# A change to a kernel

A Trainium2 kernel in raw Bass. Each change is traced through the code before it is run; then its result is given, and at the end why.

## The inputs

From the reference program:

~~~python
D_MODEL = 1024
BATCH = 1
SEQ = 512
DEPTH = 2
GRID_W = 64
CTX_LEN = 256
N_AB = (DEPTH + 1) // 2
N_C = DEPTH // 2
A_HEADS = 8
A_KV_HEADS = 2
A_HEAD_DIM = 64
A_WIDTH = A_HEADS * A_HEAD_DIM
A_KV_WIDTH = A_KV_HEADS * A_HEAD_DIM
WINDOW = 128
Q_BLOCK = WINDOW
ROPE_BASE = 10000.0
B_WIDTH = D_MODEL // 2
CONV_W = 3
AB_IN_WIDTH = 2 * A_WIDTH + 2 * A_KV_WIDTH + 4 * B_WIDTH
AB_OUT_WIDTH = A_WIDTH + B_WIDTH
C_HEADS = 8
C_KEY_DIM = 128
C_VAL_DIM = D_MODEL // C_HEADS
C_F_WIDTH = C_HEADS * C_KEY_DIM
C_I_WIDTH = C_HEADS * C_VAL_DIM
C_IN_WIDTH = 3 * C_F_WIDTH + 2 * C_I_WIDTH
CHUNK = 32
DEEPNORM_ALPHA = (2 * DEPTH) ** 0.25
DEEPNORM_BETA = (8 * DEPTH) ** -0.25
LN_EPS = 1e-5
RMS_EPS = 1e-6
N_EVEN = (DEPTH + 1) // 2
N_ODD = DEPTH // 2
HEAD_DIM = 64
ATT_HEADS = D_MODEL // (2 * HEAD_DIM)
ATT_WIDTH = ATT_HEADS * HEAD_DIM
ROPE_DIM = HEAD_DIM // 4
ROPE_THETA = 500000.0
DILATED_BRANCHES = ((128, 1), (512, 4), (2048, 16))
ATT_BLOCK = 128
NEG_INF = -1e30
def setup_inputs(seed=0):
    out = dict(first_inputs(seed))
    for name, value in second_inputs(seed + 1).items():
        if name != "x":
            out[name + "_2"] = value
    return out
def setup_inputs(seed=0):
    import zlib
    import numpy as np
    out = dict(_drawn_inputs(seed))
    spreads = {}
    factors = {'ctx': 3.771,
     'sink_ab': 64.0,
     'gnorm_c': 6.724,
     's5_a_re_2': 200.0,
     'rg_conv_b_2': 3.287,
     'rg_b_r_2': 62.602,
     'rg_b_i_2': 26.327,
     's5_a_im_2': 30.32,
     's5_log_dt_2': 36.08,
     's5_b_re_2': 42.248,
     's5_b_im_2': 40.176,
     's5_c_re_2': 41.632,
     's5_c_im_2': 40.872}
    for name, (base, spread) in spreads.items():
        noise = np.random.default_rng([zlib.crc32(name.encode()), seed]).standard_normal(out[name].shape)
        drawn = base * np.exp(spread * noise) if base else spread * noise
        out[name] = __import__('jax').numpy.asarray(drawn.astype(out[name].dtype))
    for name, factor in factors.items():
        out[name] = (out[name] * factor).astype(out[name].dtype)
    return out
~~~

## The kernel

This version passes the check below. Parts that the changes do not touch are left out, as marked.

~~~python
from contextlib import ExitStack
import numpy as np
import concourse.bass as bass
from concourse import mybir
F32 = mybir.dt.float32
U32 = mybir.dt.uint32
I32 = mybir.dt.int32
ALU = mybir.AluOpType
ACT = mybir.ActivationFunctionType
AX = mybir.AxisListType
P = 128
D = 1024
KD = D // P
L = 512
LC = 256
TL = L // P
TC = LC // P
LT = L + LC
HEADS = 8
DH = 64
AW = HEADS * DH
# ... lines 22 to 27 left out
WC = 256
WSLOTS = 3
HH = 2
LEVELS = (64, 32, 16, 8, 4, 2, 1)
# ... lines 32 to 40 stand in the diff
        at += n
    return out, at
def make_tables():
    lay, width = table_layout()
    t = np.zeros((P, width), np.float32)
    def put(name, a):
        t[:, lay[name][0]:lay[name][1]] = a
# ... lines 48 to 54 stand in the diff
    for qt in range(TL):
        q = qt * P + i[:, None]
        k = np.arange((qt + 1) * P)[None, :]
# ... lines 58 to 88 left out
    c0 = lay["cols"][0]
# ... lines 90 to 97 left out
def program(nc, a, out, stop=99):
    lay, tw = table_layout()
    ctx = ExitStack()
    with ctx:
        sems = {}
        def sem(name):
            if name not in sems:
                sems[name] = ctx.enter_context(nc.semaphore(name))
            return sems[name]
# ... lines 107 to 113 left out
        def view(at, *dims, name="part"):
            made_views[0] += 1
            t = nc.alloc_sbuf_tensor_at(f"{name}{made_views[0]}", [P, *dims], F32, offset=base + 4 * at)
            return t[(slice(None),) * (1 + len(dims))]
        TAB = view(take_words(tw), tw, name="tables")
        def tab(name, lo=0, hi=None):
            s, e = lay[name]
            return TAB[:, s + lo:(e if hi is None else s + hi)]
        IDENT, ONES = tab("ident"), tab("ones")
        VEC = view(take_words(256), 256, name="vectors")
        MOD = view(take_words(96), 2, 24, 2, name="mods")
        SM = view(take_words(512), 512, name="small")
        bc_at = take_words(2 * D)
# ... lines 127 to 129 left out
        x_at = take_words(6 * D)
        X = view(x_at, 6, D, name="resid")
        ht_at = take_words(KD * LT)
        HT = view(ht_at, KD, LT, name="acts")
        wr_at = take_words(WSLOTS * KD * WC)
        WR = view(wr_at, WSLOTS, KD, WC, name="weights_raw")
        hi_at = take_words(2 * KD * WC)
# ... lines 137 to 139 left out
        obank = [ctx.enter_context(nc.psum_tensor(f"obank{i}", [P, 512], F32)) for i in range(2)]
# ... lines 141 to 147 stand in the diff
        released = []
        w = work
        AQ = view(w, 4, LT, name="a_q")
        AKV = view(w + 3072, 2, LT, name="a_kv")
        AY = view(w + 4608, KD, LT, name="a_y")
        AGA, AGB = AY[:, 0:4, :], AY[:, 4:8, :]
        AU = view(w + 10752, 4, LT + 4, name="a_u")
        AVT = view(w + 13840, 6, P, name="a_v")
        APB = view(w + 14608, 2, 640, name="a_probs")
# ... lines 157 to 169 stand in the diff
        two_of = lambda flat, at, step: flat[:, at:at + 2 * step].rearrange("p (x t) -> p x t", x=2)
        HK, HP = [[two_of(flat, 0, LT) for flat in both] for both in (hk, hp)]
        HK_SIDES = [[two_of(flat, 0, LT + h)[:, :, 0:L] for h in LEVELS] for flat in hk]
        HP_REFS = [[two_of(flat, h - 1, LT + 1)[:, :, 0:L - h:2 * h] for h in LEVELS] for flat in hp]
        HW = [view(w + 12288 + 1024 * b, HH, L, name="h_w") for b in range(2)]
# ... lines 175 to 185 stand in the diff
        assert w + 20480 <= 53100, free
        STEPS = [(hb, j) for hb in range(HEADS // HH) for j in range(HH)]
        LAST = len(STEPS) - 1
        G_UNITS = [("g", c, part) for c in range(4) for part in range(2)]
        products = {}
        def c_slots(st):
            hb, j = STEPS[st]
            units = [("z", st + 1, part) for part in range(3)] if st + 1 < len(STEPS) else []
            if hb + 1 < HEADS // HH:
                units += [("iq"[j == 0], hb + 1, part) for part in range(2 if j == 0 else 3)]
            else:
# ... lines 197 to 203 stand in the diff
            return [halves[at[i]:at[i + 1]] for i in range(8)]
# ... lines 205 to 251 left out
        def parts(name, at, *dims):
            return nc.alloc_sbuf_tensor_at(name, [P, *dims], mybir.dt.float32r, offset=base + 4 * at)
        W_HI = parts("weights_hi", hi_at, 2, KD, WC)
# ... lines 255 to 260 stand in the diff
        OWN_HI = {"y10.0": Y1_HI[0], "y10.1": Y1_HI[1], "y11.0": Y1_HI[2], "y11.1": Y1_HI[1]}
        E_HI, E_LO = parts("e_out_hi", w + 11264, KD, L), parts("e_out_lo", w + 16384, KD, L)
        EW_HI = parts("e_weights_hi", ht_at + 4096, KD, WC)
        R_HI, R_LO = parts("r_out_hi", w + 16416, KD, L), parts("r_out_lo", w, KD, L)
# ... lines 265 to 267 left out
        HALVES = ((0, 6), (6, KF // 2))
# ... lines 269 to 274 left out
        splits = []
# ... lines 276 to 282 left out
        def wide(v):
            return v.rearrange("p k (h n) -> p (k h n)", h=1).rearrange("p (k n) -> p k n", k=4)
# ... lines 285 to 287 left out
        split_chunks = []
# ... lines 289 to 306 left out
        def read_of(label):
            _, e, k = units[label]
            return emptied[e], k
        def product_filled(unit):
            return sem("products_filled"), products[unit] + 1
        def product_emptied(unit):
            return sem("products_emptied"), products[unit] + 1
# ... lines 314 to 332 left out
        V_D, V_RCW, V_RCB, V_BR, V_BI, V_LAM = 128, 132, 164, 172, 180, 188
# ... lines 334 to 345 left out
        def cols(wap, c0, n=WC, k0=0, kt=KD):
# ... lines 347 to 364 left out
        for unit in Y_UNITS[:-3]:
# ... lines 366 to 378 left out
        for u, unit in enumerate(a_woven):
# ... lines 380 to 432 left out
        def _(pe):
            def take(label, engine):
# ... lines 435 to 438 left out
                by_engine[engine] += 1
# ... lines 440 to 452 stand in the diff
                last.then_inc(wused, 1)
                released.append((wused, 1 + sum(x is wused for x, _ in released)))
            def gemm_f(name, wt, c0, n, ctx_on, eng, lat_on=True, pieces=None, lhs=None, rhs=HT):
                wv = chunk(pieces or cols(wt, c0, n))
# ... lines 457 to 473 left out
            def split_chunk(name, pieces, kt=KD, by="a"):
                chunk(pieces, kt)
# ... lines 476 to 487 stand in the diff
                    pe.wait_ge(sem("w_lo_v"), by_v)
                else:
                    pe.wait_ge(sem("w_lo"), len(splits) - by_v)
                return w_hi, w_lo
# ... lines 492 to 497 left out
            def out_wide(name, wt, yh, yl, tiles_ready=None, rows_ready=None, before=None, c0=0):
                for c in range(c0, 2):
                    pair = []
                    for ci in range(2):
                        rows = wt[ci * 512:(ci + 1) * 512, c * 512:(c + 1) * 512].rearrange("(k p) n -> p k n", p=P)
                        hi, lo = (wide(v) for v in split_chunk(f"{name}{c}.{ci}", [(None, 4, rows)], KD))
                        by_rows = rows_ready and c == 0
                        for t, ks in ([(t, (k,)) for k in range(4) for t in range(TL)] if by_rows else
# ... lines 506 to 514 left out
                            o, ts = pair[t // 2][:, t % 2 * 512:(t % 2 + 1) * 512], slice(t * P, (t + 1) * P)
# ... lines 516 to 630 left out
            def mod_next(s):
                if s:
                    mod_turn(*MODS[s - 1])
                mod_rows(*MODS[s])
# ... lines 635 to 682 left out
            pe.wait_ge(sem("tables_in"), 16)
# ... lines 684 to 706 left out
            pe.wait_ge(sem("tables_in"), 32)
# ... lines 708 to 744 left out
            def between(unit):
# ... lines 746 to 763 left out
                ms = slice(m * P, (m + 1) * P)
# ... lines 765 to 776 left out
            for c in range(4):
                hi, lo = split_chunk(f"yc0.{c}", head_rows(c))
# ... lines 779 to 785 left out
            for t in range(TL):
                pe.wait_ge(sem("x1_ready"), t + 1)
# ... lines 788 to 793 left out
            pe.wait_ge(*read_of("h1.2"))
            pe.wait_ge(*read_of("h1.3"))
            wc = a["w_in_c"][0]
            C_COLS = {"q": 0, "i": 3072, "g": 4096}
            def c_pieces(kind, key):
                if kind == "z":
                    return [(d * P, P, wc[:, 1024 * (1 + d) + key * P:1024 * (1 + d) + (key + 1) * P]
# ... lines 801 to 841 stand in the diff
                W = HW[(7 * st + i) % 2]
                for c in range(TL):
                    cs = slice(c * P, (c + 1) * P)
# ... lines 845 to 851 left out
            def inside(st, whole):
                hb, j = STEPS[st]
                I_ = HI[hb % 2]
                pe.wait_ge(*read_of(f"lv{st}.6"))
# ... lines 856 to 862 left out
            def s5_rows():
# ... lines 864 to 866 left out
                pe.transpose(ps[:, 0:64], SROW[0:64, :], IDENT[0:64, 0:64]).then_inc(filled, 1)
            def turn_heads(hb, ps):
                pe.wait_ge(sem("c_y"), hb + 1)
# ... lines 870 to 876 stand in the diff
            for t in (4, 5):
# ... lines 878 to 892 stand in the diff
                Q_, I_ = HQ[q], HI[q]
                slots = c_slots(st)
                def between(i):
                    for kind, key, part, half in slots[i]:
# ... lines 897 to 907 left out
                    gate_row(1, 0)
# ... lines 909 to 915 stand in the diff
                    for j in js:
# ... lines 917 to 921 left out
                pe.wait_ge(*product_emptied(("q", hb, 1)))
# ... lines 923 to 1155 left out
            for nm, wt in (("r", a["rg_w_r_2"][0]), ("i", a["rg_w_i_2"][0])):
                wv = chunk([(0, WC, wt.rearrange("h (k p) j -> p (h k) j", p=P))])
# ... lines 1158 to 1168 left out
            out_wide("om", a["od_w_out_2"][0], R_HI, lambda y, ts: R_LO[:, y, ts], rows_ready=lambda y: (sem("rg_out_lo"), y + 1))
# ... lines 1170 to 1173 left out
        def _(sp):
            sp.dma_start(TAB[:, 0:TAB_FIRST], a["tables"][:, 0:TAB_FIRST]).then_inc(sem("tables_in"), 16)
            for c0, rows, n in ROWS:
                r = c0 % P
                sp.dma_start(VR[r:r + n, c0 // P, :], rows).then_inc(sem("rows_in"), 16)
            sp.dma_start(X[:, 0:TL, :], a["x"][0].rearrange("(t p) n -> p t n", p=P)).then_inc(sem("x_in"), 16)
# ... lines 1180 to 1195 stand in the diff
            link = ch_.link
            def pair(label, dst, c, ctx_, func=ACT.Copy):
                n, t0 = (LC, L) if ctx_ else (L, 0)
# ... lines 1199 to 1201 left out
            def hi_upto(name):
                while made["a"] <= split_no[name]:
                    i = made["a"]
                    made["a"] += 1
                    slot, kt, w_hi, loaded, count_, by, done, _ = splits[i]
# ... lines 1207 to 1247 left out
            def mod_next(s):
                if s:
                    mod_columns(*MODS[s - 1])
                mod_row_copy(*MODS[s])
# ... lines 1252 to 1374 left out
            def take_product(unit):
                kind, k, part = unit
                act.wait_ge(*product_filled(unit))
                ps = product_bank(unit)
                two = ps[:, :].rearrange("p (t c) -> p t c", t=2)
                if kind == "z" and part < 2:
                    ins = act.activation(HZ[k % 2][:, part, 0:L], ps[:, 0:L], ACT.Copy)
                elif kind == "z":
                    ins = act.activation(HZ[k % 2][:, :, L:LT], two, ACT.Copy)
                elif kind == "q":
                    ins = act.activation(HQ[k % 2][:, part, :], ps[:, 0:L], ACT.Silu)
                elif kind == "i":
                    ins = act.activation(HI[k % 2][:, 2 * part:2 * part + 2, :], two, ACT.Copy)
                else:
                    if unit == G_UNITS[0]:
                        act.wait_ge(sem("hg_w"), 7 * (LAST - 1))
# ... lines 1391 to 1396 stand in the diff
                act.activation(t[:, :, :], t[:, :, :], ACT.Exp, scale=-1.0).then_inc(sem("hg_small"), 1)
# ... lines 1398 to 1402 left out
            def keys(st):
                if st >= 2:
                    act.wait_ge(sem("hg_w"), 7 * (st - 1))
                act.wait_ge(*product_emptied(("z", st, 2)))
                act.activation(HK[st % 2][:, :, :], HZ[st % 2][:, :, :], ACT.Sigmoid, scale=-1.0).then_inc(sem("hg_k"), 1)
            def state_factors(st):
                b = st % 2
                act.wait_ge(sem("hg_sums"), st + 1)
                act.activation(DEC[b], DEC[b], ACT.Exp)
                act.activation(HZ[b][:, 1, :], HP[b][:, 1, :], ACT.Exp)
                act.wait_ge(sem("hg_k"), st + 1)
                for c in range(TL + TC):
                    cs = slice(c * P, (c + 1) * P)
                    act.activation(HZ[b][:, 0, cs], HP[b][:, 0, cs], ACT.Exp, scale=-1.0, bias=PL[b][:, 0, c:c + 1])
                for c in range(TL):
                    cs = slice(c * P, (c + 1) * P)
                    act.activation(HT_[b][:, 1, cs], HP[b][:, 1, cs], ACT.Exp, scale=-1.0, bias=PL[b][:, 1, c:c + 1])
                act.activation(HT_[b][:, 0, 0:L], HP[b][:, 0, 0:L], ACT.Exp).then_inc(sem("hg_exps"), 1)
# ... lines 1421 to 1423 left out
            def root(hbs, n):
                ms = SM[:, 160:192].rearrange("p (t h) -> p t h", t=TL)[:, :, HH * hbs.start:HH * hbs.stop]
                act.wait_ge(sem("c_ms"), n)
                act.activation(ms, ms, ACT.Sqrt, scale=1.0 / P, bias=EPS_RMS).then_inc(sem("c_root"), 1)
            def s5_row_loads():
                act.wait_ge(*read_of(f"lv{LAST}.0"))
# ... lines 1430 to 1434 left out
            def heads_hi(hb):
                act.wait_ge(*fill_of(f"cy{hb}"))
                act.activation(C_HI[:, HH * hb:HH * hb + HH, :], bank(f"cy{hb}")[:, :].rearrange("p (j t) -> p j t", j=HH),
                               ACT.Copy, scale=GN).then_inc(sem("cy_hi"), 1)
# ... lines 1439 to 1444 stand in the diff
            small_exp(0)
# ... lines 1446 to 1458 stand in the diff
                slots = c_slots(st)
                def between(i):
                    for kind, key, part, half in slots[i]:
# ... lines 1462 to 1465 left out
                for part, n in enumerate((4 * HH, HH)):
                    act.wait_ge(*fill_of(f"kt{st}.{part}"))
                    act.activation(HKT[part][:, :, :], bank(f"kt{st}.{part}")[:, 0:n * P].rearrange("p (h c) -> p h c", h=n),
                                   ACT.Copy).then_inc(emptied["a"], 1)
# ... lines 1470 to 1479 stand in the diff
                if more:
                    keys(st + 1)
                    small_exp(st + 1)
# ... lines 1483 to 1490 stand in the diff
                between(5)
                if more:
# ... lines 1493 to 1547 left out
            for t in range(TL):
                act.wait_ge(sem("y_var"), t + 1)
                act.activation(SM[:, 96 + t:97 + t], SM[:, 105 + 2 * t:106 + 2 * t], ACT.Sqrt, bias=EPS_LN).then_inc(sem("y_root"), 1)
# ... lines 1551 to 1556 stand in the diff
                               ACT.Copy).then_inc(emptied["a"], 1)
# ... lines 1558 to 1562 left out
            for c in range(2):
                act.wait_ge(*fill_of(f"eu{c}"))
                act.activation(U_TOK[:, 8 * c:8 * c + 8, :, :].rearrange("p j s c -> p s j c"),
                               bank(f"eu{c}")[:, :].rearrange("p (s j c) -> p s j c", s=CH, j=8), ACT.Copy).then_inc(emptied["a"], 1)
            for k in range(2):
                s5_weights(k)
            for k in range(2):
                act.activation(SBR4[k][:, :, :, :], SBB[k].unsqueeze(2).to_broadcast([P, PAIRS, CH, SC_]),
                               ACT.Copy).then_inc(sem("s5_rep"), 1)
# ... lines 1572 to 1709 left out
        def _(dve):
# ... lines 1711 to 1860 left out
                    link(dve.tensor_tensor(blocks[:, 3, :], blocks[:, 3, :], tab("win_hi"), ALU.add))
                else:
                    link(dve.tensor_tensor(blocks[:, 2, :], blocks[:, 2, :], tab("win_lo"), ALU.add))
            def attention(kind, PB, PT, scale, sink, finish, fill=None):
                n = NT_ATT[kind] * HEADS
                for what, i in att_events(n, FILLS[kind]):
# ... lines 1867 to 1871 left out
                    elif what == "scores":
# ... lines 1873 to 1887 left out
                        if i % 2 and sink:
                            s0, b0, p0 = 64 + 8 * (qt % 2) + place - 1, col - 1, place - 1
# ... lines 1890 to 1910 left out
                    elif what == "finish":
                        qt = i
                        dve.wait_ge(sem(f"{kind}_values"), (qt + 1) * HEADS)
# ... lines 1914 to 1923 left out
            modulated(1, "h1.", (0, 2))
            layer_norm(2, "x1", 4, 6, 32)
# ... lines 1926 to 1932 stand in the diff
                z = HZ[st % 2]
                dve.wait_ge(*product_emptied(("z", st, 2)))
                dve.scalar_tensor_tensor(out=HT_[st % 2][:, :, :], in0=z[:, :, :], scalar=-1.0, in1=z[:, :, :],
                                         op0=ALU.mult, op1=ALU.max).then_inc(sem("hg_abs"), 1)
            def log_f_and_sums(st):
                b = st % 2
                dve.wait_ge(sem("hg_ln"), st + 1)
                dve.scalar_tensor_tensor(out=HT_[b][:, :, :], in0=HZ[b][:, :, :], scalar=0.0, in1=HT_[b][:, :, :],
                                         op0=ALU.min, op1=ALU.subtract).then_inc(sem("hg_lf"), 1)
# ... lines 1942 to 1945 left out
                dve.tensor_tensor_scan(HP[b][:, 0, 0:L], tab("chunk"), HT_[b][:, 0, 0:L], 0.0, ALU.mult, ALU.add)
                dve.tensor_tensor_scan(HP[b][:, 0, L:LT], tab("chunk", 0, LC), HT_[b][:, 0, L:LT], 0.0, ALU.mult, ALU.add)
                dve.tensor_tensor_scan(HP[b][:, 1, 1:L], HT_[b][:, 1, 0:L - 1], tab("chunk", 1, L), 0.0, ALU.add, ALU.mult)
                link(dve.tensor_tensor_scan(HP[b][:, 1, L + 1:LT], HT_[b][:, 1, L:LT - 1], tab("chunk", 1, LC), 0.0, ALU.add, ALU.mult))
# ... lines 1950 to 1963 left out
            def level_operand(g):
                st, li = divmod(g, 7)
                hb, j = STEPS[st]
# ... lines 1967 to 1973 left out
            def diagonal(st):
                dve.wait_ge(*fill_of(f"dg{st}"))
                src = bank(f"dg{st}")[:, 0:L].rearrange("p (j c) -> p j c", j=TL)
# ... lines 1977 to 2007 left out
                            link(ins)
# ... lines 2009 to 2019 stand in the diff
                else:
                    dve.scalar_tensor_tensor(out=o, in0=ps, scalar=QS, in1=o, op0=ALU.mult, op1=ALU.add).then_inc(emptied["v"], 1)
# ... lines 2022 to 2033 left out
            def normed_heads(hb):
                if hb == 0 or hb == 3:
                    dve.wait_ge(sem("c_root"), 2 if hb else 1)
                    ms = MS[:, :, HH * hb:HH * (hb + 1 if hb else 3)]
                    link(dve.reciprocal(ms, ms))
                dve.wait_ge(*product_emptied(("g", hb, 1)))
# ... lines 2040 to 2046 stand in the diff
            def heads_lo(hb):
                dve.wait_ge(sem("cy_hi"), hb + 1)
                dve.scalar_tensor_tensor(out=C_LO[hb][:, :, :], in0=bank(f"cy{hb}")[:, :].rearrange("p (j t) -> p j t", j=HH), scalar=GN,
                                         in1=C_HI[:, HH * hb:HH * hb + HH, :], op0=ALU.mult, op1=ALU.subtract).then_inc(emptied["v"], 1)
                dve.wait_ge(*read_of(f"cy{hb}"))
# ... lines 2052 to 2057 stand in the diff
            for st, (hb, _) in enumerate(STEPS):
                more = st + 1 < len(STEPS)
                dve.wait_ge(*product_emptied(("q", hb, 1)))
# ... lines 2061 to 2168 left out
                ins.then_inc(sem("s5_bblk"), 1)
            s5_angles()
# ... lines 2171 to 2176 stand in the diff
                    dve.wait_ge(*read_of(f"y1{c}.{t // 2}"))
                else:
# ... lines 2179 to 2389 left out
            def e_woven(unit):
# ... lines 2391 to 2402 left out
                elif unit[0] == "w_lo":
                    slot, kt, w_hi, _, _, _, done, count_ = splits[split_no[unit[1]]]
                    dve.wait_ge(done, count_)
                    dve.tensor_tensor(W_LO[slot][:, 0:kt, :], WR[:, slot, 0:kt, :], w_hi[:, 0:kt, :], ALU.subtract).then_inc(sem("w_lo_v"), 1)
                elif unit[0] == "y_lo":
                    y_lo_e(unit[1], unit[1], slice(4 if unit[1] == TL - 1 else 0, KD))
            def y_lo_e(n, t, ys):
# ... lines 2410 to 2415 stand in the diff
                while made["v"] <= split_no[name]:
                    i = made["v"]
                    made["v"] += 1
                    slot, kt, w_hi, loaded, count_, by, done, _ = splits[i]
# ... lines 2420 to 2422 left out
                    dve.wait_ge(*released[split_chunks[i - 2]])
                    dve.tensor_copy(w_hi[:, 0:kt, :], WR[:, slot, 0:kt, :]).then_inc(done, 1)
# ... lines 2425 to 2553 left out
        def _(pool):
# ... lines 2555 to 2567 left out
            def lo_upto(name):
                while made["lo"] <= split_no[name]:
# ... lines 2570 to 2573 left out
                    slot, kt, w_hi = splits[i][:3]
                    pool.wait_ge(*splits[i][6:8])
                    pool.tensor_tensor(W_LO[slot][:, 0:kt, :], WR[:, slot, 0:kt, :], w_hi[:, 0:kt, :], ALU.subtract).then_inc(sem("w_lo"), 1)
            lo_upto("q0")
            for i in range(2 * KD):
                t0, t1 = ((0, L), (L, LT))[i // KD]
                pool.wait_ge(sem("h_hi"), i + 1)
                pool.tensor_tensor(H_LO[:, i % KD, t0:t1], HT[:, i % KD, t0:t1], H_HI[:, i % KD, t0:t1], ALU.subtract).then_inc(sem("h_lo"), 1)
            lo_upto("bg1")
            for qt in range(6):
                ts = slice(qt * P, (qt + 1) * P)
# ... lines 2585 to 2587 left out
                    lo_upto("y0.3")
# ... lines 2589 to 2602 stand in the diff
                        pool.wait_ge(sem("hg_sums"), st + 2)
                    if more:
# ... lines 2605 to 2621 left out
            def s5_tables():
                link = pool_link
                def doubled(js, k):
                    n = 1 << k
                    lo, hi = slice(0, n), slice(n, 2 * n)
# ... lines 2627 to 2704 left out
~~~

## The check

Each version is built for the chip and then run in the instruction-level simulator with its race detector on. The run must end, and the outputs must be finite and agree with the reference within bounds. A version can fail by a data race, a semaphore race, a deadlock, NaN or inf, wrong values, a read of memory that it has not written, or a refusal by the build. The simulator fills memory that was never written with NaN and refuses most reads of bytes that still belong to an earlier tile.

## Change 1, to the kernel above

~~~diff
--- before.py
+++ after.py
@@ -32,9 +32,8 @@
 TWO_PI = 2.0 * np.pi
 MAGIC = 12582912.0
 def table_layout():
-    sizes = [("ident", P), ("ones", P), ("pick", 2), ("win_lo", P), ("win_hi", P), ("dil", 1280),
-             ("lv", P * len(LEVELS)), ("rot_ax", P), ("rot_pt", P),
-             ("cos_ax", L), ("sin_ax", L), ("chunk", L), ("cols", 6)]
+    sizes = [("ident", P), ("ones", P), ("pick", 8), ("cols", 8), ("lv", P * len(LEVELS)), ("rot_ax", P), ("rot_pt", P),
+             ("chunk", L), ("win_lo", P), ("win_hi", P), ("cos_ax", L), ("sin_ax", L), ("dil", 1280)]
     at, out = 0, {}
     for name, n in sizes:
         out[name] = (at, at + n)
@@ -48,7 +47,7 @@
     i = np.arange(P)
     put("ident", np.eye(P))
     put("ones", 1.0)
-    put("pick", i[:, None] % 32 == np.arange(2)[None, :])
+    put("pick", i[:, None] % 32 == np.arange(8)[None, :])
     put("win_lo", np.where(i[None, :] >= i[:, None], 0.0, NEG))
     put("win_hi", np.where(i[None, :] <= i[:, None], 0.0, NEG))
     off = 0
@@ -141,7 +140,7 @@
         filled = sem("psum_filled")
         emptied = {"v": sem("dve_emptied"), "a": sem("act_emptied")}
         units, order, by_engine = {}, [], {"v": 0, "a": 0}
-        chunks = []
+        chunks, slot_of, arrival, held_before, holder, next_slot = [], [], [], [], {}, [0]
         wload = [sem(f"weights{i}") for i in range(WSLOTS)]
         wcount = [0] * WSLOTS
         wused = sem("weights_used")
@@ -157,13 +156,15 @@
         APT = view(w + 15888, 2, 640, name="a_probs_t")
         ACV = view(w + 18192, 2, LT, name="a_conv")
         ROT = view(w + 14608, 2, L, name="rot")
-        TAB_FIRST = lay["pick"][1]
+        TAB_FIRST, DIL = lay["pick"][1], lay["dil"][0]
+        X_KEPT = nc.dram_tensor("x_kept", (TL, P, D), F32).ap()
+        x_back_after = []
         DG = view(w + 18192, KD, P, name="gate_diag_")
         VR = view(w, 2, P, name="vec_rows")
         MR = view(w + 19728, 2, WC, name="mod_rows_")
         ATMP = view(w + 20240, 2, WC, name="a_tmp")
         SC = view(w + 20752, KD, 32, name="silu_cond")
-        PICK = tab("pick")
+        PICK = tab("pick", 0, 2)
         assert w + 21008 <= 53100
         HZ, HT_ = [[view(w + 6144 * b + 1536 * k, HH, LT, name=name) for b in range(2)] for k, name in enumerate(("h_z", "h_t"))]
         hk, hp = [[view(w + 6144 * b + at, 2 * (LT + P // 2), name=name) for b in range(2)] for at, name in ((3072, "h_k"), (4608, "h_p"))]
@@ -175,11 +176,13 @@
         HQ = [view(w + 14336 + 1024 * b, HH, L, name="h_q") for b in range(2)]
         HI = [view(w + 16384 + 1536 * b, 6, HH * P, name="h_i") for b in range(2)]
         HSC = [view(bc_at + L * b, TL, P, name="h_scores") for b in range(2)]
-        HKS = view(w + 19456, L, name="h_keys")
+        own_at = lay["win_lo"][0]
+        HKS = TAB[:, own_at + 2 * D:own_at + 2 * D + L]
+        assert lay["dil"][1] == own_at + 2 * D + L
         xc = x_at + 4 * D
         HS = view(xc, 5, 2, P, name="h_states")
         HKT = [view(gt_at + D, 4 * HH, P, name="h_kt"), view(xc + 1280, HH, P, name="h_kt")]
-        HO = view(hi_at, TL, D, name="h_out")
+        HO = view(hi_at, HEADS, TL, P, name="h_out")
         CG = [view(at, TL, WC, name="c_gate") for at in (w + 14336, w + 16384, w, w + 1024)]
         HSQ = view(bc_at + D, TL, P, name="h_sq")
         GN = SM[:, 376:377]
@@ -197,7 +200,7 @@
                 units += G_UNITS[3:] if j else G_UNITS[:3]
             halves = [unit + (half,) for unit in units for half in range(2)]
             if st == LAST:
-                share = (2, 2, 2, 2, 2, 0, 0, 0)
+                share = (1, 1, 2, 2, 2, 2, 0, 0)
             else:
                 share = (2, 2, 2, 1, 0, 2, 1, 0) if len(units) == 5 else (2, 2, 2, 1, 1, 2, 2, 0)
             at = [sum(share[:i]) for i in range(9)]
@@ -255,6 +258,26 @@
         W_LO = [parts(f"weights_lo{i}", wr_at + i * KD * WC, KD, WC) for i in range(WSLOTS)]
         H_HI, H_LO = parts("ab_in_hi", x_at, KD, LT), parts("ab_in_lo", ht_at, KD, LT)
         Y_HI, Y_LO = parts("ab_out_hi", ht_at, KD, LT), parts("ab_out_lo", w + 4608, KD, LT)
+        C_XH, C_XH2 = parts("c_in_hi", x_at, TL, KD, P), parts("c_in_hi_ctx", own_at, 2, KD, P)
+        C_XL = parts("c_in_lo", ht_at, KD, LT)
+        C_SPLIT = [("i", 0)]
+        for hb, j in STEPS[:-1]:
+            C_SPLIT += [("z", HH * hb + j + 1), ("iq"[j == 0], hb + 1) if hb + 1 < HEADS // HH else ("g", 0)]
+        C_SPLIT = C_SPLIT[:15] + [("g", 1), ("g", 2), ("g", 3)]
+        C_IN_WR = [parts(f"c_w_hi{i}", wr_at + i * KD * WC, KD, WC) for i in range(WSLOTS)]
+        C_IN_HO = parts("c_w_hi_early", hi_at + KD * WC, KD, WC)
+        C_LATE = [(0, 6, parts("c_w_hi_late", w + 19456, 6, WC)), (6, KD, parts("c_w_hi_late2", bc_at + 1536, 2, WC))]
+        c_chunk, c_wr_slot, c_before = {}, [], []
+        def c_hi_homes(i):
+            if i % 2:
+                return [(0, KD, C_IN_WR[c_wr_slot[0]])]
+            return C_LATE if i >= 12 else [(0, KD, C_IN_HO)]
+        def c_parts_made(i):
+            return sum(len(c_hi_homes(n)) for n in range(i + 1))
+        def c_hi(i, k):
+            return [home[:, k - k0, :] for k0, k1, home in c_hi_homes(i) if k0 <= k < k1][0]
+        def c_x_hi(t, k):
+            return C_XH[:, t, k, :] if t < TL else C_XH2[:, t - TL, k, :]
         C_HI = parts("c_out_hi", w + 4096, KD, L)
         C_LO = [parts(f"c_out_lo{hb}", at, HH, L) for hb, at in enumerate((w + 2048, w + 3072, w + 8192, w + 11264))]
         Y1_HI = [parts(f"c_weights_hi{i}", at, KD, WC) for i, at in enumerate((xc, w + 12288, w + 9216))]
@@ -440,13 +463,21 @@
                 units[label] = (n, engine, by_engine[engine])
                 order.append(label)
                 return ring[n % 3]
-            def chunk(pieces, kt=KD):
+            def reserve(pieces, kt=KD, slot=None):
                 n = len(chunks)
-                s = n % WSLOTS
+                s = next_slot[0] if slot is None else slot
+                next_slot[0] = (s + 1) % WSLOTS
                 chunks.append((pieces, kt))
                 wcount[s] += 16 * len(pieces)
-                pe.wait_ge(wload[s], wcount[s])
-                return WR[:, s]
+                slot_of.append(s)
+                arrival.append(wcount[s])
+                held_before.append(holder.get(s))
+                holder[s] = n
+                return n
+            def chunk(pieces, kt=KD):
+                n = reserve(pieces, kt)
+                pe.wait_ge(wload[slot_of[n]], arrival[n])
+                return WR[:, slot_of[n]]
             def used_with_unit():
                 released.append((filled, len(order)))
             def used_now(last):
@@ -476,12 +507,12 @@
                 n = len(chunks) - 1
                 split_no[name] = len(splits)
                 split_chunks.append(n)
-                w_hi, w_lo = OWN_HI[name] if name in OWN_HI else W_HI[:, len(splits) % 2], W_LO[n % WSLOTS]
+                w_hi, w_lo = OWN_HI[name] if name in OWN_HI else W_HI[:, len(splits) % 2], W_LO[slot_of[n]]
                 if name == "em1.0":
                     w_hi = EW_HI
                 hi_done, hi_list = hi_of[by]
                 hi_list.append(name)
-                splits.append((n % WSLOTS, kt, w_hi, wload[n % WSLOTS], wcount[n % WSLOTS], by, hi_done, len(hi_list)))
+                splits.append((slot_of[n], kt, w_hi, wload[slot_of[n]], arrival[n], by, hi_done, len(hi_list)))
                 pe.wait_ge(hi_done, len(hi_list))
                 by_v = sum(x in split_no for x in LO_BY_V)
                 if name in LO_BY_V:
@@ -801,41 +832,83 @@
                              .rearrange("(k p) n -> p k n", p=P)) for d in range(2)]
                 return cols(wc, C_COLS[kind] + key * WC)
             C_PARTS = {"z": 3, "q": 2, "i": 3, "g": 2}
-            c_weights, c_release = {}, {}
+            c_raw, c_release, c_left = {}, {}, {}
+            c_before.extend(split_chunks[-2:])
+            def c_reserve(kind, key, slot=None):
+                c_chunk[kind, key] = n = reserve(c_pieces(kind, key), slot=slot)
+                assert n == len(released)
+                c_release[kind, key], c_left[kind, key] = n, C_PARTS[kind]
+                released.append((None, 0))
+            def c_ready(kind, key):
+                if (kind, key) not in C_SPLIT:
+                    c_reserve(kind, key)
+                    n = c_chunk[kind, key]
+                    pe.wait_ge(wload[slot_of[n]], arrival[n])
+                    c_raw[kind, key] = WR[:, slot_of[n]]
+                    return
+                i = C_SPLIT.index((kind, key))
+                if i:
+                    c_reserve(kind, key, slot_of[c_chunk["i", 0]] if i % 2 == 0 else c_odd_slot[0])
+                if (kind, key) == ("g", 3):
+                    holder[c_wr_slot[0]] = c_chunk["g", 3]
+                    x_back_after.append(len(chunks) + 1)
+                pe.wait_ge(sem("c_w_hi"), c_parts_made(i))
+                pe.wait_ge(sem("c_w_lo"), c_parts_made(i))
+                c_raw[kind, key] = None
             def product(unit):
                 product_half(unit, 0)
                 product_half(unit, 1)
             def product_half(unit, half):
                 kind, key, part = unit
                 if half == 0:
-                    if part == 0:
-                        c_weights[kind, key] = chunk(c_pieces(kind, key))
-                        c_release[kind, key] = len(released)
-                        released.append((None, 0))
+                    if (kind, key) not in c_raw:
+                        c_ready(kind, key)
                     n = products[unit] = len(products)
                     if n >= 2:
                         pe.wait_ge(sem("products_emptied"), n - 1)
                 n = products[unit]
-                wv = c_weights[kind, key]
+                wv = c_raw[kind, key]
                 ps = obank[n % 2]
-                if kind in "zq" and part < 2:
+                if wv is None:
+                    last = split_half(unit, half, ps)
+                elif part < 2:
                     for k in range(KD // 2 * half, KD // 2 * (half + 1)):
                         last = pe.matmul(ps[:, 0:L], wv[:, k, part * P:(part + 1) * P], HT[:, k, 0:L],
                                          start=k == 0, stop=k == KD - 1)
-                elif kind == "z":
+                else:
                     for k in range(KD):
                         last = pe.matmul(ps[:, half * LC:(half + 1) * LC], wv[:, k, half * P:(half + 1) * P], HT[:, k, L:LT],
-                                         start=k == 0, stop=k == KD - 1)
-                else:
-                    t = 2 * part + half
-                    for k in range(KD):
-                        last = pe.matmul(ps[:, half * WC:(half + 1) * WC], HT[:, k, t * P:(t + 1) * P], wv[:, k, :],
                                          start=k == 0, stop=k == KD - 1)
                 if half == 0:
                     return
                 last.then_inc(sem("products_filled"), 1)
-                if part == C_PARTS[kind] - 1:
+                c_left[kind, key] -= 1
+                if c_left[kind, key] == 0:
                     released[c_release[kind, key]] = (sem("products_filled"), n + 1)
+            def split_half(unit, half, ps):
+                kind, key, part = unit
+                i = C_SPLIT.index((kind, key))
+                lo = W_LO[slot_of[c_chunk[kind, key]]]
+                if kind in "zq" and part < 2:
+                    for k in range(KD // 2 * half, KD // 2 * (half + 1)):
+                        ms = slice(part * P, (part + 1) * P)
+                        pe.matmul(ps[:, 0:L], c_hi(i, k)[:, ms], C_XH[:, :, k, :], start=k == 0, stop=False)
+                        pe.matmul(ps[:, 0:L], c_hi(i, k)[:, ms], C_XL[:, k, 0:L], start=False, stop=False)
+                        last = pe.matmul(ps[:, 0:L], lo[:, k, ms], C_XH[:, :, k, :], start=False, stop=k == KD - 1)
+                elif kind == "z":
+                    o, ms = ps[:, half * LC:(half + 1) * LC], slice(half * P, (half + 1) * P)
+                    for k in range(KD):
+                        pe.matmul(o, c_hi(i, k)[:, ms], C_XH2[:, :, k, :], start=k == 0, stop=False)
+                        pe.matmul(o, c_hi(i, k)[:, ms], C_XL[:, k, L:LT], start=False, stop=False)
+                        last = pe.matmul(o, lo[:, k, ms], C_XH2[:, :, k, :], start=False, stop=k == KD - 1)
+                else:
+                    t = 2 * part + half
+                    o = ps[:, half * WC:(half + 1) * WC]
+                    for k in range(KD):
+                        pe.matmul(o, c_x_hi(t, k), c_hi(i, k), start=k == 0, stop=False)
+                        pe.matmul(o, c_x_hi(t, k), lo[:, k, :], start=False, stop=False)
+                        last = pe.matmul(o, C_XL[:, k, t * P:(t + 1) * P], c_hi(i, k), start=False, stop=k == KD - 1)
+                return last
             def levels(st, i):
                 pe.wait_ge(sem("hg_w"), 7 * st + i + 1)
                 ps = take(f"lv{st}.{i}", "v")
@@ -870,7 +943,7 @@
                 for j in range(HH):
                     for t in range(TL):
                         h = HH * hb + j
-                        last = pe.transpose(ps[:, j * L + t * P:j * L + (t + 1) * P], HO[:, t, h * P:(h + 1) * P], IDENT)
+                        last = pe.transpose(ps[:, j * L + t * P:j * L + (t + 1) * P], HO[:, h, t, :], IDENT)
                 last.then_inc(filled, 1)
             product(("z", 0, 0))
             product(("z", 0, 1))
@@ -878,15 +951,22 @@
                 pe.wait_ge(sem("x1_ready"), t + 1)
                 turn_tiles("h1.", X, (t,), "va"[t % 2])
             product(("q", 0, 0))
+            c_reserve("i", 0)
             pe.wait_ge(*read_of("h1.4"))
             pe.wait_ge(*read_of("h1.5"))
             product(("z", 0, 2))
             product(("q", 0, 1))
             mod_next(14)
+            pe.wait_ge(sem("c_in_lo"), 1)
+            product(("i", 0, 2))
+            c_odd_slot = [slot_of[-1]]
+            mod_next(15)
+            c_wr_slot.append(slot_of[-1])
+            c_before.append(len(chunks) - 1)
+            pe.wait_ge(sem("c_in_lo_v"), 2)
             product(("i", 0, 0))
-            mod_next(15)
+            pe.wait_ge(sem("c_in_lo"), 3)
             product(("i", 0, 1))
-            product(("i", 0, 2))
             mod_turn(1, 11)
             for st, (hb, hj) in enumerate(STEPS):
                 b, q = st % 2, hb % 2
@@ -909,7 +989,7 @@
                 between(0)
                 if st:
                     inside(st - 1, True)
-                pe.wait_ge(*product_emptied(("i", hb, 2)))
+                pe.wait_ge(*product_emptied(("i", hb, 2 if hb else 1)))
                 for part, js in enumerate((range(0, 4), range(4, 5))):
                     pe.wait_ge(*read_of(f"kt{st}.{part}"))
                     ps = take(f"su{st}.{part}", "v")
@@ -1180,16 +1260,20 @@
             sp.dma_start(X[:, TL:6, :], a["ctx"][0].rearrange("(t p) n -> p t n", p=P)).then_inc(sem("x_in"), 16)
             for n, (pieces, kt) in enumerate(chunks):
                 if n == 10:
-                    sp.dma_start(TAB[:, TAB_FIRST:tw], a["tables"][:, TAB_FIRST:tw]).then_inc(sem("tables_in"), 16)
-                if n >= WSLOTS:
-                    sp.wait_ge(*released[n - WSLOTS])
+                    sp.dma_start(TAB[:, TAB_FIRST:DIL], a["tables"][:, TAB_FIRST:DIL]).then_inc(sem("tables_in"), 16)
+                if held_before[n] is not None:
+                    sp.wait_ge(*released[held_before[n]])
                 for c0, m, src in pieces:
-                    slot = WR[:, n % WSLOTS]
+                    slot = WR[:, slot_of[n]]
                     if c0 == "rows":
                         p0, p1, k0, k1 = m
-                        sp.dma_start(slot[p0:p1, k0:k1, :], src).then_inc(wload[n % WSLOTS], 16)
+                        sp.dma_start(slot[p0:p1, k0:k1, :], src).then_inc(wload[slot_of[n]], 16)
                         continue
-                    sp.dma_start(wide(slot)[:, 0:m, :] if c0 is None else slot[:, 0:kt, c0:c0 + m], src).then_inc(wload[n % WSLOTS], 16)
+                    sp.dma_start(wide(slot)[:, 0:m, :] if c0 is None else slot[:, 0:kt, c0:c0 + m], src).then_inc(wload[slot_of[n]], 16)
+                if n == x_back_after[0]:
+                    for t in range(TL):
+                        sp.wait_ge(sem(f"x_kept{t}"), 16)
+                        sp.dma_start(X[:, t, :], X_KEPT[t]).then_inc(sem(f"x_back{t}"), 16)
         @block.scalar
         def _(act):
             ch_ = Chain(act, "act_chain")
@@ -1391,6 +1475,13 @@
                     ins = act.activation(CG[k][:, 2 * part:2 * part + 2, :], two, ACT.Silu)
                 ins.then_inc(sem("products_emptied"), 1)
             DEC = [SM[:, 128 + 12 * b:140 + 12 * b] for b in range(2)]
+            def c_weights_hi(i):
+                n = c_chunk[C_SPLIT[i]]
+                for before in (c_before[:2], c_before[2:])[i] if i < 2 else (c_chunk[C_SPLIT[i - 2]],):
+                    act.wait_ge(*released[before])
+                act.wait_ge(wload[slot_of[n]], arrival[n])
+                for k0, k1, home in c_hi_homes(i):
+                    act.activation(home[:, :, :], WR[:, slot_of[n], k0:k1, :], ACT.Copy).then_inc(sem("c_w_hi"), 1)
             def small_exp(st):
                 t = HT_[st % 2]
                 act.wait_ge(sem("hg_abs"), st + 1)
@@ -1439,6 +1530,7 @@
             take_product(("z", 0, 0))
             take_product(("z", 0, 1))
             h1_tile(5)
+            c_weights_hi(0)
             take_product(("q", 0, 0))
             take_product(("z", 0, 2))
             keys(0)
@@ -1446,13 +1538,14 @@
             log1p(0)
             take_product(("q", 0, 1))
             mod_next(14)
+            take_product(("i", 0, 2))
+            mod_next(15)
+            state_factors(0)
+            c_weights_hi(1)
             take_product(("i", 0, 0))
-            state_factors(0)
             level_exp(0)
             level_exp(1)
-            mod_next(15)
             take_product(("i", 0, 1))
-            take_product(("i", 0, 2))
             mod_columns(1, 11)
             for st, (hb, d) in enumerate(STEPS):
                 more = st + 1 < len(STEPS)
@@ -1470,10 +1563,14 @@
                 if st == 0:
                     gate_table(1, 0)
                 level_exp(7 * st + 2)
+                if not more:
+                    c_weights_hi(2 * st + 2)
                 between(0)
                 if st == LAST:
                     s5_row_loads()
                 level_exp(7 * st + 3)
+                if more:
+                    c_weights_hi(2 * st + 2)
                 between(1)
                 level_exp(7 * st + 4)
                 between(2)
@@ -1483,8 +1580,12 @@
                 level_exp(7 * st + 5)
                 if more:
                     log1p(st + 1)
+                else:
+                    c_weights_hi(2 * st + 3)
                 between(3)
                 level_exp(7 * st + 6)
+                if more:
+                    c_weights_hi(2 * st + 3)
                 between(4)
                 if more:
                     state_factors(st + 1)
@@ -1551,6 +1652,7 @@
                 square_x(1, t, C_JUNK)
             act.wait_ge(sem("x2_ready"), 4)
             act.dma_start(EPOS.bitcast(I32), a["positions_2"][0].partition_broadcast(P)).then_inc(sem("pos_in"), 16)
+            act.dma_start(TAB[:, DIL:tw], a["tables"][:, DIL:tw]).then_inc(sem("dil_in"), 16)
             def s5_weights(k):
                 act.wait_ge(*fill_of(f"sw{k}1"))
                 act.activation(SWT[k][:, 8:16, :], bank(f"sw{k}1")[:, :].rearrange("p (j c) -> p j c", j=8),
@@ -1926,7 +2028,17 @@
             if stop <= 1:
                 return
             modulated(1, "h1.", (4,))
+            for t in range(6):
+                if t < TL:
+                    dve.wait_ge(sem(f"x_kept{t}"), 16)
+                dve.wait_ge(*read_of(f"h1.{t}"))
+                home = C_XH[:, t] if t < TL else C_XH2[:, t - TL]
+                dve.tensor_copy(home, HT[:, :, t * P:(t + 1) * P]).then_inc(sem("c_in_hi"), 1)
             QS = 128.0 ** -0.5
+            def c_in_lo(t):
+                dve.wait_ge(*product_filled(("q", 0, 1)))
+                ts = slice(t * P, (t + 1) * P)
+                dve.tensor_tensor(C_XL[:, :, ts], HT[:, :, ts], C_XH[:, t], ALU.subtract).then_inc(sem("c_in_lo_v"), 1)
             DEC = [SM[:, 128 + 12 * b:140 + 12 * b].rearrange("p (h c) -> p h c", h=HH) for b in range(2)]
             PL = [SM[:, 352 + 12 * b:364 + 12 * b].rearrange("p (h c) -> p h c", h=HH) for b in range(2)]
             def abs_z(st):
@@ -2009,11 +2121,11 @@
             def across(st):
                 dve.wait_ge(*fill_of(f"oi{st}"))
                 ps = bank(f"oi{st}")[:, 0:L].rearrange("p (t c) -> p t c", t=TL)
-                dve.tensor_scalar(HO[:, :, st * P:(st + 1) * P], ps, QS, None, ALU.mult).then_inc(emptied["v"], 1)
+                dve.tensor_scalar(HO[:, st], ps, QS, None, ALU.mult).then_inc(emptied["v"], 1)
                 dve.wait_ge(*read_of(f"oi{st}"))
             def inside(st, whole):
                 dve.wait_ge(*fill_of(f"oo{st}"))
-                o = HO[:, :, st * P:(st + 1) * P]
+                o = HO[:, st]
                 ps = bank(f"oo{st}")[:, 0:L].rearrange("p (t c) -> p t c", t=TL)
                 if whole:
                     dve.tensor_scalar(o, ps, QS, None, ALU.mult).then_inc(emptied["v"], 1)
@@ -2040,7 +2152,7 @@
                 for t in range(TL):
                     for j in range(HH):
                         h = HH * hb + j
-                        o = HO[:, t, h * P:(h + 1) * P]
+                        o = HO[:, h, t, :]
                         last = dve.scalar_tensor_tensor(out=o, in0=o, scalar=MS[:, t, h:h + 1], in1=CG[hb][:, t, j * P:(j + 1) * P],
                                                         op0=ALU.mult, op1=ALU.mult)
                 last.then_inc(sem("c_y"), 1)
@@ -2052,6 +2164,8 @@
             MS = SM[:, 160:192].rearrange("p (t h) -> p t h", t=TL)
             abs_z(0)
             log_f_and_sums(0)
+            c_in_lo(0)
+            c_in_lo(1)
             state_operands(0)
             dve.wait_ge(*read_of("mod1.11"))
             gate_diag(1, 0)
@@ -2171,6 +2285,8 @@
             Y_TMP = view(w + 18432, 2, 512, name="y_tmp")
             def y1_join(c, t):
                 dve.wait_ge(*tile_done("y1", c, t))
+                if c == 0:
+                    dve.wait_ge(sem(f"x_back{t}"), 16)
                 ins = dve.tensor_tensor(Y_TMP[:, t % 2, :], tile_bank("y1", c, t), GT[:, 0, c * 512:(c + 1) * 512], ALU.mult)
                 if t % 2:
                     ins.then_inc(emptied["v"], 1)
@@ -2410,6 +2526,7 @@
                 ts = slice(t * P, (t + 1) * P)
                 dve.wait_ge(sem("ey_hi"), n + 1)
                 dve.tensor_tensor(E_LO[:, ys, ts], EY[:, ys, ts], E_HI[:, ys, ts], ALU.subtract).then_inc(sem("ey_lo"), 1)
+            dve.wait_ge(sem("dil_in"), 16)
             attention("E", EPB, EPT, 0.125, False, finish_e, e_woven)
             y_lo_e(TL, TL - 1, slice(0, 4))
             def hi_upto(name):
@@ -2589,14 +2706,36 @@
                 pool.wait_ge(sem("y_hi"), qt + 1)
                 pool.tensor_tensor(Y_LO[:, :, ts], AY[:, :, ts], Y_HI[:, :, ts], ALU.subtract).then_inc(sem("y_lo"), 1)
             lo_upto("yc0.3")
+            def c_weights_lo(i):
+                s = slot_of[c_chunk[C_SPLIT[i]]]
+                pool.wait_ge(sem("c_w_hi"), c_parts_made(i))
+                for k0, k1, home in c_hi_homes(i):
+                    pool.tensor_tensor(W_LO[s][:, k0:k1, :], WR[:, s, k0:k1, :], home[:, :, :], ALU.subtract).then_inc(sem("c_w_lo"), 1)
             if stop >= 2:
+                for t in range(TL):
+                    pool.wait_ge(sem("x1_ready"), t + 1)
+                    pool.dma_start(X_KEPT[t], X[:, t, :]).then_inc(sem(f"x_kept{t}"), 16)
+                c_weights_lo(0)
+                pool.wait_ge(sem("c_in_hi"), 6)
+                pool.wait_ge(*product_filled(("z", 0, 2)))
+                in_tiles = lambda v: v.rearrange("p k (t c) -> p t k c", c=P)
+                pool.tensor_tensor(in_tiles(C_XL[:, :, L:LT]), in_tiles(HT[:, :, L:LT]), C_XH2[:, :, :, :], ALU.subtract).then_inc(sem("c_in_lo"), 1)
+                pool.wait_ge(*product_filled(("q", 0, 1)))
+                for t in (2, 3):
+                    ts = slice(t * P, (t + 1) * P)
+                    pool.tensor_tensor(C_XL[:, :, ts], HT[:, :, ts], C_XH[:, t], ALU.subtract).then_inc(sem("c_in_lo"), 1)
                 pool.wait_ge(sem("hg_sums"), 1)
                 level_args(0)
                 level_args(1)
+                c_weights_lo(1)
                 for st in range(len(STEPS)):
                     more = st + 1 < len(STEPS)
                     for i in range(2, 7):
                         level_args(7 * st + i)
+                        if i == (3 if more else 2):
+                            c_weights_lo(2 * st + 2)
+                        if i == (6 if more else 5):
+                            c_weights_lo(2 * st + 3)
                     if st == LAST:
                         lo_upto("y10.0")
                     if more:
~~~

### Trace

1. Hunks in order.
- `table_layout`/`pick`: new order, `pick` and `cols` 8 wide.
- Weight bookkeeping: `slot_of`, `arrival`, `held_before`, `holder`, `next_slot`.
- `TAB_FIRST, DIL`, DRAM `X_KEPT`, `PICK` sliced to 2.
- `HKS` moves into the table tail; `HO` becomes [HEADS, TL, P].
- Last-step `share` becomes (1,1,2,2,2,2,0,0).
- New float32r homes: `C_XH` over X tiles 0-3, `C_XH2` over tables, `C_XL` over HT, weight high parts in slot, `hi_at` and late homes.
- `reserve`/`chunk`/`split_chunk`; PE `c_reserve`, `c_ready`, `split_half`; product order i02, i00, i01.
- SP: tables up to `DIL`, slot waits, X restored. ACT: `c_weights_hi`, `dil_in`. DVE: `c_in_hi`, `c_in_lo`, X and dil waits. Pool: X saved, `c_weights_lo`, low parts of the input.

2. Tables. Widths: 128+128+8+8+896+128+128+512+128+128+512+512+1280 = 4496 words, against 4488 before. From `win_lo` to the end is 128+128+512+512+1280 = 2560 = 2*1024+512, so the new assert holds. `C_XH2` takes 2048 words, covering win, cos, sin and 768 words of dil; `HKS` takes the last 512. Visible takes plus 21008 come to about 52998 if the hidden gate table is 2048 words; 8 words of growth fits under 53100 there, though the hidden take keeps this from being exact.

3. Is dil read before it is loaded? SP now loads only to `DIL`. ACT loads the rest after `x2_ready` reaches 4, which follows the C block on DVE, and DVE waits `dil_in` 16 before `attention("E"`. The printed mask adds are DVE's. Earlier PE readers of `C_XH2` and `HKS` precede the `y1` joins behind `x2_ready`. Win and cos/sin are overwritten after `read_of("h1.t")`, past layer 0's attention.

4. X overwrite. Pool waits `x1_ready` t+1 and DMAs X[t] out, incrementing its own `x_kept{t}`. DVE waits 16 there and `read_of(f"h1.{t}")`, meaning PE has transposed X[t] and the copy reached HT. Then `C_XH[:, t]` is written. One semaphore per DMA matters because a shared one could be filled early by another transfer's engines, as the Trainium skill's DMA page warns; that hazard is absent here.

5. Restore. At g3, `c_reserve` runs first, so `len(chunks)+1` is n_g3+2, the second y1 chunk. SP has by then issued n_g3+1, in the slot whose holder was set to g3's chunk, and so has waited for g3's last product. That is PE's last read of `C_XH`. `y1_join` with c=0 waits `x_back{t}` 16. Closed.

6. HT turned into `C_XL` in place. Raw readers are z0 and q0. Pool changes tiles 4,5 after `c_in_hi` 6 and z02 filled; tiles 2,3 after q01 filled; DVE changes 0,1 after q01 filled. PE order is z00 z01 q00 z02 q01, so all raw reads are done. i02 waits `c_in_lo` 1 (tiles 4,5), i00 waits `c_in_lo_v` 2, i01 waits `c_in_lo` 3. All match t = 2*part+half.

7. Slots. Let z0, q0, i0 take s0, s1, s2; mod14 takes s0, mod15 s1. `c_odd_slot` is read after i02, which reserves nothing, so it is s0; `c_wr_slot` after mod15 is s1. Even C chunks go through s2, odd ones through s0, and s1 holds odd high parts. The assertion `n == len(released)` holds if each earlier chunk appends one release, which mod's `used_with_unit` does. After g3 in s0 the next slot is s1, whose holder is g3; then s2 held by g2.

8. `C_SPLIT`: 0 i0, 1 z1, 2 q1, 3 z2, 4 i1, ..., 10 q3, 11 z6, 12 i3, 13 z7, 14 g0, 15-17 g1-g3. Does `C_IN_HO` collide with HO? It starts at `hi_at`+2048, which is HO[4]. Its last user is i=10, q3, consumed in step 4. HO[4] is written by `inside(4)` in step 5, after a PE fill issued later than q3. Matmuls complete in program order, so the overwrite is safe. HO[3] ends at 2048 exactly.

9. Late homes. w+19456..20992 lies past `HI[1]` and over the mod rows and condition; those end with `mod_turn(1, 11)` before the loop, and i=12 is made in step 5. `bc_at`+1536..2048 is past HSC (1024) and HSQ (1536). Where `SROW` lives is left out.

10. Counts. ACT makes 0, 1, then 2st+2, 2st+3; step 7 makes 16, 17. Even i≥12 add 2 to both semaphores through `c_parts_made`. Pool uses the same order and sums. Each has one writing engine.

11. Deadlock, start. ACT: h1_tile(5), hi(0), q00, z02, keys, q01, mod14, i02, mod15, state_factors, hi(1), i00. Pool's lo(0) needs hi(0). hi(0) needs the last two yc splits released and i0 loaded, neither of which needs later ACT work. i02 (product 5) needs four emptied, z02's. DVE's `c_in_lo` follows `log_f_and_sums(0)`, fed by log1p before q01. hi(1) needs mod15, which PE issues straight after i02. No cycle.

12. Deadlock, steps. Step 1: hi(4) before `between(1)` waits q1, consumed in step 0; hi(5) before `between(4)` waits z2, done in PE slots 0-2. PE first needs i=4 at slot 3; Pool's lo(4) follows `level_args` 3 of that step. Step 6: g1 part 0 falls in slot 6, after hi(15). Step 7: 10 halves; g1.1 in slots 0,1, g2 in 2,3, g3 in 4,5. hi(16) needs g0; hi(17) before `between(3)` needs g1, done by slot 1. Lo(17) comes after argument 5, before slot 4 needs it unless hidden waits differ.

13. Could the new g3 wait on the y10.0 load block something? Pool's `lo_upto("y10.0")` follows lo(17). Where its high part is made is left out; its printed home overlaps the states, which points to a late place.

14. Legality. Pool touches SBUF only. PSUM groups: each half finishes before the next `start` in that bank, and the three-way split accumulates start to stop. Moving operands are 512 or 256 columns. `turn_heads`, `normed_heads`, `across` and `inside` all use the [h, t] layout of HO.

15. Weighing: nothing traced fails. The riskiest access is the in-place X and HO-region reuse, closed by `sp.wait_ge(*released[held_before[n]])` with `holder[c_wr_slot[0]]`, and by PE order before `inside(4)`. Remaining doubt sits in hidden aliases. A pass is forecast.

Verdict before the run: it passes the check (chance of passing: 72 in 100).

### Result

The version passed the check. It also gave the right result on a Trainium2 chip.

## Why change 1 passed

A near version failed with a data race:

~~~text
RaceCondition: Single-core race (core 0)
READ(acts8_56) without proper synchronization with prior op WRITE(acts8_56) which is DVE instruction #477, but this READ is only synchronized with DVE instructions through #475.
Prior Instruction I-15122 : DVE TensorScalarPtr wait:S[psum_filled]>=215 out=[dt.float32@acts8_56_set+512:[[6144, 128], [1, 128]]] in=[dt.float32@ring1_set:[[1024, 128], [1, 128]], dt.float32@mods3_51_set+65:[[96, 128], [1, 1]], dt.float32@mods3_51_set+49:[[96, 128], [1, 1]]] op0=AluOpType.mult reverse0=False op1=AluOpType.add reverse1=False apply_transpose=False is_tensor_scalar_addr=False is_scalar_tensor_tensor=False is_tensor_tensor_scan=False negate_second_output=False 
[cut]
~~~

From that version to this one:

~~~diff
--- before.py
+++ after.py
@@ -2032,6 +2032,5 @@
                 if t < TL:
                     dve.wait_ge(sem(f"x_kept{t}"), 16)
-                if t % 2:
-                    dve.wait_ge(*read_of(f"h1.{t}"))
+                dve.wait_ge(*read_of(f"h1.{t}"))
                 home = C_XH[:, t] if t < TL else C_XH2[:, t - TL]
                 dve.tensor_copy(home, HT[:, :, t * P:(t + 1) * P]).then_inc(sem("c_in_hi"), 1)
~~~

The easiest place to break it is the DVE loop that copies `HT` into `C_XH` and `C_XH2`. Two of the conditions that must hold there: PE must have transposed X[t] before its bytes become `C_XH`, and the evacuated tile must have landed in `HT` before `tensor_copy` reads it; for tile 4 the second rests on `dve.wait_ge(*read_of(f"h1.{t}"))`.

`turn_tiles` alternates engines by "va"[t % 2], so DVE itself writes the even tiles. The near version waited only `if t % 2`, leaving DVE to read its own writes of tile 4 on program order. Its message names a DVE write to `acts8_56` (`HT`) at offset 512, which is k = 0 of tile 4, with the read synchronized only through #475 while the write is #477. The reader is cut off, but of the copies to which the repair adds a wait (t = 0, 2 and 4) only that of t = 4 reads tile 4. Tile 4 is the even tile written last, by `modulated(1, "h1.", (4,))`.

The deciding rule comes from the message and agrees with the Trainium skill's VectorE page: the drain does not make a same-engine read after write safe. No chip run of the near version is shown. That page saw one intervening DVE op remove its measured hazard, and here the copies of tiles 0 to 3 lie between.

The trace in hindsight. Step 4 decided it by quoting the right wait, but used it mainly for overwriting X. "the copy reached HT" touches the second condition; that DVE reads its own even-tile writes was not raised, and step 15 named other accesses as riskiest. Step 2's "about 52998" is wrong: the takes with a 2048-word gate table and 21008 sum to 52992. The other recounted numbers hold, among them 4496, 4488, the `C_SPLIT` order and the step shares. The pass settles, for this run, the doubts on the gate table, on hidden Pool waits in step 12, on aliases and on the y10.0 high part. Steps 2, 7, 9, 12 and 13 leaned on left-out lines.

To carry over. When an added Vector copy reads tiles that two engines evacuate in turn, check that the completion wait covers the tiles the Vector engine wrote itself, since program order there does not make the read safe.
